# A change to a kernel

A Trainium2 kernel in raw Bass for eight cores. Each change is traced through the code before it is run; then its result is given, and at the end why.

## The inputs

From the reference program:

~~~python
D_MODEL = 1024
BATCH = 1
SEQ = 512
DEPTH = 1
CHUNK = 64
Q_BLOCK = 128
HEAD_DIM = 64
N_HEADS_FOX = D_MODEL // (2 * HEAD_DIM)
N_HEADS_DIFF = D_MODEL // (2 * HEAD_DIM)
FOX_WIDTH = N_HEADS_FOX * HEAD_DIM
DIFF_WIDTH = N_HEADS_DIFF * HEAD_DIM
MIX_WIDTH = FOX_WIDTH + DIFF_WIDTH
DIFF_HALF = HEAD_DIM // 2
IN_PROJ_WIDTH = 3 * FOX_WIDTH + N_HEADS_FOX + 3 * DIFF_WIDTH
REL_BUCKETS = 32
REL_MAX_DIST = 128
PLE_DIM = 256
PEER_HEADS = 8
PEER_N_KEYS = 128
PEER_N_EXPERTS = PEER_N_KEYS * PEER_N_KEYS
PEER_KEY_DIM = 256
PEER_TOPK = 16
PEER_TOKEN_BLOCK = 128
EPS = 1e-6
NEG_INF = -1e30
kernel_name = "fox_diffattn_peer_hybrid_layer"
_drawn_inputs = setup_inputs
def setup_inputs(seed: int = 0) -> dict:
    key = jax.random.key(seed)
    ks = jax.random.split(key, 32)
    nrm = lambda k, shape, scale: jax.random.normal(k, shape, jnp.float32) * scale
    gain = lambda k, shape: 1.0 + 0.1 * jax.random.normal(k, shape, jnp.float32)
    return {
        "x": nrm(ks[0], (BATCH, SEQ, D_MODEL), 1.0),
        "p": nrm(ks[1], (DEPTH, BATCH, SEQ, PLE_DIM), 1.0),
        "mix_norm": gain(ks[2], (DEPTH, D_MODEL)),
        "w_in": nrm(ks[3], (DEPTH, D_MODEL, IN_PROJ_WIDTH), D_MODEL ** -0.5),
        "b_f": 3.0 + 0.5 * jax.random.normal(ks[4], (DEPTH, N_HEADS_FOX), jnp.float32),
        "fox_q_gain": gain(ks[5], (DEPTH, HEAD_DIM)),
        "fox_k_gain": gain(ks[6], (DEPTH, HEAD_DIM)),
        "diff_q_gain": gain(ks[7], (DEPTH, DIFF_HALF)),
        "diff_k_gain": gain(ks[8], (DEPTH, DIFF_HALF)),
        "lambda_q1": nrm(ks[9], (DEPTH, DIFF_HALF), 0.1),
        "lambda_k1": nrm(ks[10], (DEPTH, DIFF_HALF), 0.1),
        "lambda_q2": nrm(ks[11], (DEPTH, DIFF_HALF), 0.1),
        "lambda_k2": nrm(ks[12], (DEPTH, DIFF_HALF), 0.1),
        "diff_sub_gain": gain(ks[13], (DEPTH, HEAD_DIM)),
        "rel_bias_table": nrm(ks[14], (REL_BUCKETS, N_HEADS_DIFF), 0.5),
        "w_out": nrm(ks[15], (DEPTH, MIX_WIDTH, D_MODEL), MIX_WIDTH ** -0.5),
        "peer_norm": gain(ks[16], (DEPTH, D_MODEL)),
        "peer_w_query": nrm(ks[17], (DEPTH, D_MODEL, PEER_HEADS * PEER_KEY_DIM), D_MODEL ** -0.5),
        "peer_sub_keys": nrm(ks[18], (DEPTH, PEER_HEADS, 2, PEER_N_KEYS, PEER_KEY_DIM // 2),
                             (PEER_KEY_DIM // 2) ** -0.5),
        "peer_expert_in": nrm(ks[19], (DEPTH, PEER_N_EXPERTS, D_MODEL), D_MODEL ** -0.5),
        "peer_expert_out": nrm(ks[20], (DEPTH, PEER_N_EXPERTS, D_MODEL), 0.5),
        "ple_norm": gain(ks[21], (DEPTH, D_MODEL)),
        "ple_w_gate": nrm(ks[22], (DEPTH, D_MODEL, D_MODEL), D_MODEL ** -0.5),
        "ple_w_proj": nrm(ks[23], (DEPTH, PLE_DIM, D_MODEL), PLE_DIM ** -0.5),
    }
def setup_inputs(seed=0):
    import zlib
    import numpy as np
    out = dict(_drawn_inputs(seed))
    spreads = {}
    factors = {'lambda_q2': 3.573, 'ple_norm': 3.442}
    for name, (base, spread) in spreads.items():
        noise = np.random.default_rng([zlib.crc32(name.encode()), seed]).standard_normal(out[name].shape)
        drawn = base * np.exp(spread * noise) if base else spread * noise
        out[name] = __import__('jax').numpy.asarray(drawn.astype(out[name].dtype))
    for name, factor in factors.items():
        out[name] = (out[name] * factor).astype(out[name].dtype)
    return out
~~~

## The kernel

This version passes the check below. Parts that the changes do not touch are left out, as marked.

~~~python
from contextlib import ExitStack
import numpy as np
import concourse.bass as bass
from concourse import mybir
ALU = mybir.AluOpType
ACT = mybir.ActivationFunctionType
AX_X = mybir.AxisListType.X
F32 = mybir.dt.float32
F32R = mybir.dt.float32r
U32 = mybir.dt.uint32
CORES = 8
P = 128
SEQ = 512
D = 1024
OWN = SEQ // CORES
# ... lines 16 to 21 left out
TILES = SEQ // P
CHUNKS = D // P
HEAD = 64
HALF = HEAD // 2
HEADS = 8
PAIRS = HEADS // 2
# ... lines 28 to 30 left out
NEAR = MAX_DIST + OWN
# ... lines 32 to 39 left out
STEPS = HEADS // 2
ROUNDS = HEADS // QUARTERS
QUERY_BYTES = CHUNKS * 4 * KEY_DIM * 4
# ... lines 43 to 51 left out
UNITS = TILES + 2 * PAIRS + TILES
K_UNIT = TILES
VD_UNIT = TILES + 2 * PAIRS
BLOCKS = 16
K_BLOCK, VD_BLOCK = 4, 12
RAW_RING, SPLIT_RING = 3, 5
DVE_BLOCKS = (0, 1, 2, 3)
P_RING = 4
LOW_AT = 32
IDENT, MEAN64, MEAN32, SAME, IDENT2, IOTA, TURN = 0, 128, 256, 384, 512, 576, 592
CONST_COLS = 720
def slot(b):
    return (b - BLOCKS) % SPLIT_RING - 1 if (b - BLOCKS) % SPLIT_RING else SPLIT_RING - 1
def layer(nc, x_t, x, x_own_t, x_own, consts, own_masks, rows8, cols, peer_rows, lambdas, b_f, bucket_hot, rel_table,
          w_blocks, w_forget, w_q, w_out, w_query, sub_keys, experts, w_gate, w_proj, p_t, out,
          rel_flat):
    with ExitStack() as whole:
        def sem(name):
            return whole.enter_context(nc.semaphore(name))
        at = [(nc.sbuf_base + 31) // 32 * 32]
        def sb(name, shape, dtype=F32):
            size = int(np.prod(shape[1:])) * 4
            t = nc.alloc_sbuf_tensor_at(name, shape, dtype, offset=at[0])
            at[0] += (size + 31) // 32 * 32
            assert at[0] <= nc.sbuf_usable_end, (name, at[0] - nc.sbuf_usable_end)
            return t
        def sb_at(name, shape, offset, end, dtype=F32):
            size = int(np.prod(shape[1:])) * 4
            assert offset + size <= end, (name, offset + size - end)
            return nc.alloc_sbuf_tensor_at(name, shape, dtype, offset=offset)
# ... lines 82 to 88 stand in the diff
        col = sb("col", [P, 24])
        QF_G, KF_G, QD_G, KD_G, SUB_G = 0, 1, 2, 3, 4
        OWN_G = (8, 16)
        small = sb("small", [P, 76])
# ... lines 93 to 96 left out
        eps, sign = small[:, 64:65], small[:, 65:66]
# ... lines 98 to 100 left out
        inv = sb("inv", [P, 12])
        early_at = at[0]
        w_query0 = sb("w_query0", [P, CHUNKS, 2, 2 * KEY_DIM])
        early_end = at[0]
# ... lines 105 to 111 stand in the diff
        x_dup1 = sb_at("x_dup1", [P, D], sk_at, at[0])
        c_rows = sb_at("c_rows", [P, SEQ], sk_at, at[0], F32R)
        hot_raw = sb_at("hot_raw", [LOW_AT + HEADS, PAIRS * P], early_at + 7 * SEQ * 4, early_end)
        e_rows = sb_at("e_rows", [P, SEQ], early_at + 7 * SEQ * 4, early_end, F32R)
        head_hot = sb_at("head_hot", [P, PAIRS, P], sk_at + SEQ * 4, at[0], F32R)
        own_c = sb_at("own_c", [HEADS, 2, OWN], sk_at + 2 * SEQ * 4, at[0])
        rel_sb = sb_at("rel_sb", [P, REL_COLS // P, HEADS], sk_at + 2 * SEQ * 4 + P * 4, at[0])
        own_forward = sb_at("own_forward", [P, HEADS], sk_at + 2 * SEQ * 4 + P * 8, at[0])
        late_at = at[0]
        nT_hi = sb("nT_hi", [P, CHUNKS, SEQ], F32R)
        nT_lo = sb("nT_lo", [P, CHUNKS, SEQ], F32R)
# ... lines 123 to 126 left out
        near_bias = sb("near_bias", [P, NEAR, HEADS])
# ... lines 128 to 130 left out
        w_f_parts = sb_at("w_f_parts", [P, CHUNKS, P], w_p_at, at[0], F32R)
        gate_at = at[0]
        f_mask = sb("f_mask", [P, SEQ])
        q_hot = sb("q_hot", [P, 2 * PAIRS, P])
        kT = sb("kT", [P, 2, SEQ])
        k_sq_at = at[0]
        k_sq = sb("k_sq", [P, SEQ])
        k_lo = sb_at("k_lo", [P, SEQ], k_sq_at, at[0], F32R)
        k_hi = sb("k_hi", [P, SEQ], F32R)
        mean_hi = sb("mean_hi", [P, 2, P], F32R)
        k_ri = sb("k_ri", [P, SEQ])
# ... lines 142 to 144 left out
        v_sb = sb("v_sb", [P, TILES, FOX_WIDTH])
        p_at = at[0]
        p_sb = sb("p_sb", [P, P_RING, SEQ])
        lam_tmp = sb_at("lam_tmp", [P, 64], p_at, at[0])
        lam_row = sb_at("lam_row", [P, 4 * HALF], p_at + 256, at[0])
        w_f = sb_at("w_f", [P, CHUNKS, HEADS], p_at + 1024, at[0])
        bf = sb_at("bf", [HEADS, 1], p_at + 2048, at[0])
        hot = sb_at("hot", [BUCKETS, REL_COLS], p_at + 2080, at[0])
        table = sb_at("table", [BUCKETS, HEADS], p_at + 2080 + REL_COLS * 4, at[0])
        mean_diag = sb_at("mean_diag", [P, TILES, P], p_at + 3 * SEQ * 4, at[0])
        pT_at = at[0]
        pT = sb("pT", [P, PAIRS, TILES, P])
        q_sq = sb_at("q_sq", [P, 512], pT_at + 2048, at[0])
# ... lines 158 to 164 stand in the diff
        x_raw = sb("x_raw", [P, CHUNKS, X_AT + SEQ])
        x_sb = sb("x_sb", [P, TILES, D])
        wq_sb = sb_at("wq_sb", [P, CHUNKS, D], wide_at, at[0])
        w_o = sb_at("w_o", [P, CHUNKS, D], wide_at, at[0])
        end = at[0]
        at[0] = late_at
        w_query_late = sb("w_query_late", [P, STEPS - 2, CHUNKS, 2, 2 * KEY_DIM])
        turned_ring = sb_at("turned_ring", [P, 2 * (STEPS - 2), 2 * D], late_at, at[0])
        w_g_late = sb("w_g_late", [P, CHUNKS - EARLY_GATES, D])
# ... lines 174 to 181 left out
        w_query1 = sb("w_query1", [P, CHUNKS, 2, 2 * KEY_DIM])
        query_ring = sb_at("query_ring", [P, 2, 2 * D], at[0] - QUERY_BYTES, at[0])
        w_query_of = [w_query0, w_query1] + [w_query_late[:, k] for k in range(STEPS - 2)]
        w_g_first = sb_at("w_g_first", [P, D], bias_at, w_p_at)
# ... lines 186 to 221 left out
        small_in, x_in = sem("small_in"), [sem(f"x_in{i}") for i in range(TILES)]
# ... lines 223 to 225 left out
        wquery_in = [sem(f"wquery_in{k}") for k in range(STEPS)]
        sk_in, own_in, wg_in, ple_in = sem("sk_in"), sem("own_in"), sem("wg_in"), sem("ple_in")
        mask_in, late_in = sem("mask_in"), sem("late_in")
        rel_moved, bias_ready = sem("rel_moved"), sem("bias_ready")
        filled, eps_ready = sem("filled"), sem("eps_ready")
        ones_ready = sem("ones_ready")
        x_sq, x_mean, x_ln, x_ri, own_ri = sem("x_sq"), sem("x_mean"), sem("x_ln"), sem("x_ri"), sem("own_ri")
        own_ps = sem("own_ps")
# ... lines 234 to 240 stand in the diff
        f_done, f_step, c_ready, c_moved = sem("f_done"), sem("f_step"), sem("c_ready"), sem("c_moved")
        f_low = sem("f_low")
        rel_ps, rel_out = sem("rel_ps"), sem("rel_out")
        lam_step, lam_exp, scaled = sem("lam_step"), sem("lam_exp"), sem("scaled")
        proj_done, v_out = sem("proj_done"), sem("v_out")
        q_sums = sem("q_sums")
        q_ps, q_step, q_rt, q_turned, q_ready = sem("q_ps"), sem("q_step"), sem("q_rt"), sem("q_turned"), sem("q_ready")
        k_squared, k_mean, k_ln, k_inv, k_ready = (sem("k_squared"), sem("k_mean"), sem("k_ln"), sem("k_inv"),
# ... lines 249 to 251 left out
        s_done, s_far, s_max, s_neg, s_shift = sem("s_done"), sem("s_far"), sem("s_max"), sem("s_neg"), sem("s_shift")
        p_ready, t_inv, diag_ready = sem("p_ready"), sem("t_inv"), sem("diag_ready")
        pT_done, pT_ready, o_done, o_out = sem("pT_done"), sem("pT_ready"), sem("o_done"), sem("o_out")
# ... lines 255 to 269 left out
        gate_ps, gated, lifted, added, stored = sem("gate_ps"), sem("gated"), sem("lifted"), sem("added"), sem("stored")
        OUT_BANKS, MS_BANKS, TURN_BANKS, DUP_BANK, QY_BANKS = (6, 1), (7, 5), (2, 3), 3, (4, 5)
        QYT_BANK, Y_BANKS, GATE_BANKS, PLE_BANK = 6, (7, 4), (0, 1), 6
        S_BANKS, PT_BANK, PROJ_BANK, MEAN_BANK, O_BANK = (0, 1), 2, 4, 6, 7
# ... lines 274 to 282 stand in the diff
        TURNED_ORDER = (0, 2, 4, 6, 1, 3, 5, 7)
        PICKS_FROM = (0, 1, 8) + tuple(range(TOPK, PICKS, TOPK))
        COPY_AT = (14, 18)
        CHOOSE_AT = (10, 24)
# ... lines 287 to 291 left out
        def low_made(engine, b):
            if b in DVE_BLOCKS:
                engine.wait_ge(dve_lo_made, b + 2)
            else:
                engine.wait_ge(lo_made, b - K_BLOCK + 1)
        def slot_free(engine, b):
            if b < K_BLOCK - 1:
                engine.wait_ge(vf_part, b + 1)
            else:
                engine.wait_ge(proj_done, TILES if b < K_BLOCK else K_UNIT + b - K_BLOCK + 1)
        def quarter(r):
            return slice(r * GROUP, (r + 1) * GROUP)
        def columns(r):
            return slice(r * QUARTER_D, (r + 1) * QUARTER_D)
# ... lines 306 to 313 left out
        with nc.Block("layer") as block:
            @block.sync
            def _(sp):
                def load_block(b):
                    if b >= RAW_RING:
                        low_made(sp, b - RAW_RING)
                    sp.dma_start(w_raw[:, b % RAW_RING, :], w_blocks[b]).then_inc(raw_in[b % RAW_RING], 16)
# ... lines 321 to 327 left out
                def load_first_query(first, last):
                    sp.dma_start(w_query0[:, first:last].rearrange("p c s n -> p (c s n)"),
                                 w_query[0][:, first * 4 * KEY_DIM:last * 4 * KEY_DIM]).then_inc(wquery_in[0], 16)
                def load_keys(rnd):
                    half = ROUNDS * QUARTERS * KEYS
                    sp.dma_start(sk[:, rnd].rearrange("p s c n -> p (s c n)"),
                                 sub_keys[:, rnd * half:(rnd + 1) * half]).then_inc(sk_in, 16)
                def load_out_weights(k):
                    sp.dma_start(w_o[:, 2 * k:2 * k + 2, :],
                                 w_out.rearrange("(c p) n -> p c n", p=P)[:, 2 * k:2 * k + 2, :]).then_inc(wo_in[k], 16)
# ... lines 338 to 343 left out
                load_block(1)
# ... lines 345 to 347 left out
                load_block(2)
                load_turned(4, 6, 8)
                load_block(3)
                sp.dma_start(con[:], consts).then_inc(con_in, 16)
                sp.dma_start(fz[:, 5, :], rows8[:, 0:SEQ]).then_inc(small_in, 16)
                sp.dma_start(bf[:], b_f).then_inc(small_in, 16)
                for i in range(TILES):
# ... lines 355 to 357 left out
                for at_row in (0, LOW_AT):
                    sp.dma_start(hot_raw[at_row:at_row + HEADS, :], rows8[:, SEQ:]).then_inc(small_in, 16)
                load_block(K_BLOCK)
# ... lines 361 to 364 left out
                sp.wait_ge(n_lo, CHUNKS)
                sp.wait_ge(n_own_ready, 1)
                for k in range(2):
                    load_query_weights(k)
                load_block(K_BLOCK + 1)
                sp.wait_ge(x_sq, TILES)
# ... lines 371 to 390 stand in the diff
                    if b == K_BLOCK + 8:
                        sp.dma_start(w_p[:], w_proj.rearrange("(c p) n -> p c n", p=P)).then_inc(ple_in, 16)
# ... lines 393 to 410 stand in the diff
                sp.wait_ge(proj_done, UNITS)
                for k in range(2, STEPS):
                    sp.dma_start(w_query_late[:, k - 2].rearrange("p c s n -> p (c s n)"),
                                 w_query[k]).then_inc(wquery_in[k], 16)
# ... lines 415 to 420 left out
            def _(pool):
# ... lines 422 to 424 left out
                nc.gpsimd.memset(q_hot[:], 0.0).then_inc(filled, 1)
                nc.gpsimd.memset(sign[0:OWN], 1.0).then_inc(filled, 1)
# ... lines 427 to 441 left out
                low_part(K_BLOCK)
                pool.wait_ge(con_in, 16)
                nc.gpsimd.tensor_copy(mean_hi[:].rearrange("p m q -> p (m q)"),
                                      con[:, MEAN64:MEAN32 + P]).then_inc(hot_ready, 1)
# ... lines 446 to 448 left out
                pool.wait_ge(hot_ready, 2)
                nc.gpsimd.memset(e_rows[:].bitcast(F32), 0.0).then_inc(e_zero, 1)
                low_part(K_BLOCK + 1)
# ... lines 452 to 462 stand in the diff
                        low_part(b)
                pool.wait_ge(h_ps, 2)
                for j in range(PICKS):
# ... lines 466 to 469 left out
                    elif j >= FIRST_RING:
# ... lines 471 to 482 left out
            def _(pe):
# ... lines 484 to 488 left out
                def value_chunk(c):
                    b, s = c // 2, slice(c % 2 * 512, (c % 2 + 1) * 512)
# ... lines 491 to 496 left out
                    if c < CHUNKS - 1:
                        for i in range(TILES):
                            product(i, nT_hi, hi, c == 0, False)
                        pe.wait_ge(n_lo, c + 1)
                        for i in range(TILES):
# ... lines 502 to 522 left out
                def turn_means():
                    pe.wait_ge(ones_ready, 1)
                    pe.wait_ge(mean_turn, TILES)
# ... lines 526 to 529 left out
                def wide_chunk(u, c):
# ... lines 531 to 542 left out
                    pe.wait_ge(lo_made, b - K_BLOCK + 1)
# ... lines 544 to 549 left out
                    else:
                        i = u % TILES
# ... lines 552 to 557 left out
                def narrow(bank, width, chunks, weight, stationary, n_chunks=CHUNKS, first=0):
                    for c in chunks:
                        for half in range(2):
                            t = nc.tensor.matmul(banks[half * OWN:(half + 1) * OWN, bank, 0:width], stationary(c),
                                                 weight(c, half), start=(c == first), stop=(c == n_chunks - 1))
                    return t
                def key_means(n):
# ... lines 565 to 574 left out
                    nc.tensor.matmul(banks[:, MEAN_BANK, :], mean, k_lo[:], start=False, stop=True).then_inc(k_mean, 1)
                def pair_scores(n):
                    if n < PAIRS:
# ... lines 578 to 581 left out
                        if n == 0:
                            pe.wait_ge(hot_ready, 2)
                            pe.wait_ge(c_moved, 5)
                            pe.wait_ge(q_ready, 6)
                        nc.tensor.matmul(banks[:, S_BANKS[n % 2], :], q_hot[:, n, :], keys, start=True, stop=False)
                        nc.tensor.matmul(banks[:, S_BANKS[n % 2], :], head_hot[:, n, :], c_rows[:], start=False, stop=True).then_inc(s_done, 1)
                        return
                    pe.wait_ge(s_max, score_of(n))
# ... lines 590 to 617 stand in the diff
                    at_col = n * OWN
                    for i in tiles:
                        for g in range(2):
                            s = slice(g * OWN, (g + 1) * OWN)
                            t = nc.tensor.matmul(banks[s, O_BANK, at_col:at_col + OWN],
                                                 v_sb[:, i, m * P + g * HEAD:m * P + (g + 1) * HEAD], pT[:, m, i, s],
                                                 start=(first and i == 0), stop=(i == TILES - 1), skip_group_check=True)
                    if last:
                        t.then_inc(o_done, 1)
                def fox_values(n):
                    pe.wait_ge(pT_ready, n + 1)
                    pe.wait_ge(v_out, TILES)
                    if n == 0:
                        pe.wait_ge(q_ready, 6)
                    times_values(n, range(TILES), True, True)
                def diff_values(i):
                    pe.wait_ge(pT_ready, 2 * PAIRS)
                    pe.wait_ge(v_out, TILES + i + 1)
                    if i == 0:
                        pe.wait_ge(o_out, 1)
                    for n in range(PAIRS, 2 * PAIRS):
                        times_values(n, [i], n == PAIRS, i == TILES - 1 and n == 2 * PAIRS - 1)
                def queries():
# ... lines 641 to 646 left out
                    t.then_inc(q_ps, 1)
                def turn_queries():
# ... lines 649 to 651 left out
                    for j in range(PAIRS):
                        t = nc.tensor.transpose(banks[:, QT_BANK, j * P:(j + 1) * P], q_tok[:, j * P:(j + 1) * P], ident)
# ... lines 654 to 660 left out
                def own_forget():
                    pe.wait_ge(c_ready, 4)
                    nc.tensor.matmul(banks[:, C_BANK, 0:HEADS], own_c[:].rearrange("g a t -> g (a t)"),
                                     con[0:HEADS, IDENT:IDENT + HEADS], start=True, stop=True).then_inc(c_moved, 1)
                    pe.wait_ge(c_moved, 2)
                    nc.tensor.matmul(banks[:, C_BANK, 0:HEADS], con[OWN:P, TURN:TURN + P], own_forward[OWN:P, :],
                                     start=True, stop=True).then_inc(c_moved, 1)
                def own_inverse_rms():
                    pe.wait_ge(con_in, 16)
                    pe.wait_ge(x_ri, 1)
                    nc.tensor.matmul(banks[:, REL_BANK, 0:1], con[OWN:P, TURN:TURN + P], rstd[OWN:P, TILES - 1:TILES],
                                     start=True, stop=True).then_inc(own_ps, 1)
                between = {}
                def after(u, c, step, *args):
                    between.setdefault((u, c), []).append((step, args))
                after(K_UNIT, 1, turn_means)
                after(K_UNIT, 3, own_inverse_rms)
                after(K_UNIT, 7, queries)
                after(K_UNIT, 7, key_means, 0)
                after(K_UNIT + 1, 5, own_forget)
                after(K_UNIT + 2, 1, turn_queries)
                for n in range(2 * PAIRS):
                    u = K_UNIT + n
                    if n:
                        after(u + 1, 3, key_means, n)
                    if n == 0:
                        after(u + 2, 5, pair_scores, n)
                        after(u + 3, 1, turn_weights, n)
                        after(u + 3, 6, fox_values, n)
                    elif n < PAIRS:
                        after(u + 2, 0, pair_scores, n)
                        after(u + 2, 6, turn_weights, n)
# ... lines 693 to 701 stand in the diff
                    forget_chunk(c)
                    if c == 1:
                        distances()
                for u in range(K_UNIT, UNITS):
                    for c in range(CHUNKS):
# ... lines 707 to 709 left out
                def by_quarters(bank, chunks, weight, stationary, first, last, at_col=0, width=QUARTER_D):
                    for c in chunks:
                        for r in range(QUARTERS):
                            t = nc.tensor.matmul(banks[quarter(r), bank, at_col:at_col + width], stationary(c),
                                                 weight(c, r), start=(c == first), stop=(c == last))
                    return t
                def project_out(g, chunks):
                    return by_quarters(OUT_BANKS[g], chunks, lambda c, r: w_o[:, c, columns(r)],
                                       lambda c: oT[:, c, g * GROUP:(g + 1) * GROUP], 0, CHUNKS - 1)
# ... lines 719 to 721 left out
                diff_values(TILES - 1)
# ... lines 723 to 727 left out
                nc.tensor.matmul(banks[:, PROJ_BANK, 0:PAIRS * OWN], con[:, MEAN64:MEAN64 + P],
# ... lines 729 to 735 left out
                def own_mean(k):
                    pe.wait_ge(m_sq, k + 1)
                    nc.tensor.matmul(banks[:, MS_BANKS[k // GROUPS], k:k + 1], con[:, SAME:SAME + P],
                                     own_ssq[:, k:k + 1], start=True, stop=True).then_inc(m_ps, 1)
                def turn_own(k):
                    if k == GROUPS:
                        pe.wait_ge(dup_out, 4)
                    for j in range(2):
                        pe.wait_ge(h_ready, 2 * k + j + 1)
                        if k:
                            pe.wait_ge(own_T, 2 * k + j - 1)
                        nc.tensor.transpose(banks[:, TURN_BANKS[j], 0:P], h[:, k % GROUPS, j * P:(j + 1) * P],
                                            ident).then_inc(own_turned, 1)
                def own_chunk(g, c):
# ... lines 750 to 756 stand in the diff
                    for j in range(2):
                        pe.wait_ge(own_T, 2 * g + j + 1)
                        t = by_quarters(QY_BANKS[k % 2], range(j, CHUNKS, 2),
                                        lambda c, r: w_query_of[2 * rnd + r // 2][:, c, r % 2, :],
                                        lambda c: own_chunk(g, c), 0, CHUNKS - 1)
                    t.then_inc(qy_ps, 1)
                def turn_query(k):
# ... lines 764 to 766 left out
                    for c in range(2):
                        t = nc.tensor.transpose(banks[:, QYT_BANK, c * P:(c + 1) * P],
                                                q_own[:, k % 2, c * P:(c + 1) * P], ident)
                    t.then_inc(qy_turned, 1)
                def query_scores(k):
# ... lines 772 to 775 left out
                    elif k == 1:
                        pe.wait_ge(h_ready, 4)
                    for c in range(2):
                        for r in range(QUARTERS):
                            t = nc.tensor.matmul(banks[quarter(r), S_BANKS[k % 2], c * KEYS:(c + 1) * KEYS],
# ... lines 781 to 783 left out
                def copy_tokens(g, half):
# ... lines 785 to 789 left out
                    for part in range(2):
# ... lines 791 to 793 left out
                        nc.tensor.matmul(banks[:, DUP_BANK, part * QUARTER_D:(part + 1) * QUARTER_D],
                                         con[quarter(r), SAME:SAME + P], n_sb[quarter(r), g, :], start=True,
# ... lines 796 to 863 left out
            def _(act):
# ... lines 865 to 921 left out
                def key_squares(n):
                    act.wait_ge(proj_done, K_UNIT + n + 1)
                    if n:
                        act.wait_ge(k_mean, n)
                    for squares in (k_sq, k_hi):
                        nc.scalar.activation(squares[:], banks[:, PROJ_BANK + n % 2, :], ACT.Square).then_inc(k_squared, 1)
                def key_inverse(n):
                    act.wait_ge(k_mean, n + 1)
# ... lines 930 to 934 left out
                def key_high_rows(n):
                    act.wait_ge(k_ready, n + 1)
                    if n > PAIRS:
                        act.wait_ge(s_done, score_of(n))
                    for g in range(2):
                        s = slice(g * HEAD, (g + 1) * HEAD)
                        nc.scalar.copy(k_parts[s, g, :], kT[s, n % 2, :]).then_inc(k_high_rows, 1)
# ... lines 942 to 962 left out
                act.wait_ge(o_done, PAIRS + 1)
# ... lines 964 to 979 left out
                def query_out(k):
# ... lines 981 to 994 left out
                    nc.scalar.copy(scores[:, k].rearrange("p c n -> p (c n)"),
                                   banks[:, S_BANKS[k % 2], 0:2 * KEYS]).then_inc(sc_out, 1)
# ... lines 997 to 1046 left out
            def _(dve):
# ... lines 1048 to 1052 left out
                def value_out(t, u):
                    dve.wait_ge(proj_done, u + 1)
                    if t == 0:
                        dve.wait_ge(x_ri, 1)
                    if t >= TILES:
                        dve.wait_ge(o_done, PAIRS)
                    bank = PROJ_BANK + u % 2 if t >= TILES else VF_BANKS[t]
                    nc.vector.tensor_scalar(v_sb[:, t % TILES, :], banks[:, bank, :], rstd[:, t % TILES:t % TILES + 1],
                                            None, ALU.mult).then_inc(v_out, 1)
# ... lines 1062 to 1091 left out
                dve.wait_ge(x_sq, TILES)
                nc.vector.tensor_scalar(mean_eps, ssq, 1.0 / D, EPS, ALU.mult, ALU.add).then_inc(x_mean, 1)
# ... lines 1094 to 1103 left out
                dve.wait_ge(e_zero, 1)
# ... lines 1105 to 1113 left out
                nc.vector.tensor_tensor(fz[:, 0, :], banks[0:HEADS, F_BANK, :], fz[:, 3, :], ALU.add).then_inc(f_step, 1)
# ... lines 1115 to 1119 left out
                nc.vector.tensor_scalar(fz[:, 3, :], fz[:, 0, :], bf[:, 0:1], 0.0, ALU.add, ALU.min).then_inc(f_step, 1)
                nc.vector.tensor_scalar(col[:, QF_G:QF_G + 1], col[:, QF_G:QF_G + 1], col[:, KF_G:KF_G + 1],
                                        HEAD ** -0.5, ALU.mult, ALU.mult).then_inc(scaled, 1)
# ... lines 1123 to 1130 left out
                for j in range(2):
                    nc.vector.tensor_reduce(lam[:, j:j + 1], lam_tmp[:, 32 * j:32 * j + 32], AX_X,
                                            ALU.add).then_inc(lam_step, 1)
# ... lines 1134 to 1140 left out
                nc.vector.tensor_tensor_scan(fz[:, 2, :], fz[:, 0, :], fz[:, 3, :], 0.0, ALU.mult,
                                             ALU.add).then_inc(f_step, 1)
# ... lines 1143 to 1149 left out
                for half in range(2):
                    nc.vector.tensor_copy(own_c[:, half, :], fz[:, 2, OWN_AT:SEQ]).then_inc(c_ready, 1)
                dve.wait_ge(c_moved, 1)
                nc.vector.tensor_copy(own_forward[:], banks[:, C_BANK, 0:HEADS]).then_inc(c_moved, 1)
                dve.wait_ge(c_moved, 3)
                for half in range(2):
                    s = slice(half * OWN, (half + 1) * OWN)
                    nc.vector.tensor_copy(c_col[s, :], banks[s, C_BANK, half:HEADS:2]).then_inc(c_moved, 1)
                dve.wait_ge(q_ps, 1)
# ... lines 1159 to 1163 left out
                nc.vector.tensor_reduce(q_ms[0:OWN, 0, 0:8], q_sq[0:OWN].rearrange("p (g d) -> p g d", d=HEAD), AX_X,
                                        ALU.add).then_inc(q_sums, 1)
                nc.vector.tensor_reduce(q_ms[OWN:P, 0, :], q_sq[OWN:P].rearrange("p (g d) -> p g d", d=HALF), AX_X,
                                        ALU.add).then_inc(q_sums, 1)
                dve.wait_ge(q_sums, 2)
                nc.vector.tensor_scalar(q_ms[0:OWN, 1, :].rearrange("p (g a) -> p g a", a=2),
                                        q_ms[0:OWN, 0, 0:8].unsqueeze(2).to_broadcast([OWN, 8, 2]), 1.0 / HEAD, None,
# ... lines 1171 to 1178 left out
                def sign_of_tiles():
# ... lines 1180 to 1182 left out
                    nc.vector.tensor_scalar(sign[OWN:P], lam[OWN:P, 4:5], -LAMBDA_INIT, None,
                                            ALU.add).then_inc(lam_step, 1)
                def spread_queries():
# ... lines 1186 to 1189 left out
                    for g in range(2):
                        s = slice(g * HEAD, (g + 1) * HEAD)
                        nc.vector.tensor_scalar(q_hot[s, 0:PAIRS, g * OWN:(g + 1) * OWN], turned_q[s, :, 0:OWN],
                                                col[s, QF_G:QF_G + 1], None, ALU.mult).then_inc(q_ready, 1)
                    for r in range(4):
                        s, m = slice(r * HALF, (r + 1) * HALF), r % 2
                        nc.vector.tensor_scalar(q_hot[s, PAIRS:, m * OWN:(m + 1) * OWN], turned_q[s, :, OWN:P],
                                                col[s, QD_G:QD_G + 1], None, ALU.mult).then_inc(q_ready, 1)
                def key_norm(n):
                    dve.wait_ge(k_inv, n + 1)
                    if 2 <= n < PAIRS + 2:
                        dve.wait_ge(s_done, n - 1)
                    nc.vector.tensor_tensor(kT[:, n % 2, :], banks[:, PROJ_BANK + n % 2, :], k_ri[:],
                                            ALU.mult).then_inc(k_ready, 1)
                def split_queries(part):
                    dve.wait_ge(q_ready, 6)
                    for g in range(2) if part == 0 else ():
                        s = slice(g * HEAD, (g + 1) * HEAD)
                        nc.vector.tensor_copy(q_high[s, g], q_hot[s, PAIRS:, :]).then_inc(q_parts, 1)
                    if part:
# ... lines 1210 to 1216 stand in the diff
                    for g in range(2):
                        s, other = slice(g * HEAD, (g + 1) * HEAD), slice((1 - g) * HEAD, (2 - g) * HEAD)
                        dve.wait_ge(k_high_rows, 2 * (n - PAIRS) + g + 1)
                        nc.vector.tensor_tensor(k_parts[other, g, :], kT[s, n % 2, :], k_parts[s, g, :].bitcast(F32),
                                                ALU.subtract).then_inc(k_low_rows, 1)
                def score_max(n, g):
                    s = score_of(n, g)
# ... lines 1224 to 1230 stand in the diff
                        dve.wait_ge(bias_ready, n - PAIRS + 1)
                    if not fox_pair:
                        near = near_bias[:, :, 2 * (n - PAIRS) + g]
                        farthest = far_top[:, s % P_RING:s % P_RING + 1]
                        nc.vector.tensor_tensor_reduce(out=p_sb[:, s % P_RING, 0:FAR], in0=banks[:, S_BANKS[g], 0:FAR],
                                                       in1=d_mask[:, 0:FAR], scale=1.0, scalar=LOWEST, op0=ALU.add,
                                                       op1=ALU.max, accum_out=farthest).then_inc(s_far, 1)
                        nc.vector.tensor_tensor_reduce(out=p_sb[:, s % P_RING, FAR:], in0=banks[:, S_BANKS[g], FAR:],
                                                       in1=near, scale=1.0, scalar=LOWEST, op0=ALU.add,
# ... lines 1240 to 1245 left out
                    nc.vector.tensor_tensor_reduce(out=p_sb[:, s % P_RING, :], in0=banks[:, S_BANKS[n % 2], :],
                                                   in1=f_mask[:], scale=1.0, scalar=LOWEST, op0=ALU.add, op1=ALU.max,
                                                   accum_out=top[:, s:s + 1]).then_inc(s_max, 1)
                    dve.wait_ge(s_max, s + 1)
                    nc.vector.tensor_scalar(shift0[:, n:n + 1], top[:, s:s + 1], c_col[:, n:n + 1], -1.0, ALU.add,
                                            ALU.mult).then_inc(s_neg, 1)
                    dve.wait_ge(s_neg, n + 1)
                    nc.vector.tensor_tensor(shift[:, s:s + 1], shift0[:, n:n + 1], c_col[:, n:n + 1],
                                            ALU.add).then_inc(s_shift, 1)
                def weight_diag(n, g):
# ... lines 1256 to 1258 left out
                    dve.wait_ge(p_ready, s + 1)
                    nc.vector.reciprocal(inv[:, s:s + 1], total[:, s:s + 1]).then_inc(t_inv, 1)
                    dve.wait_ge(t_inv, s + 1)
                    if n < PAIRS:
# ... lines 1263 to 1278 stand in the diff
                                          banks[:, O_BANK, 0:PAIRS * OWN]).then_inc(o_out, 1)
                def pair_weights(n):
                    for g in range(tiles_of(n)):
                        score_max(n, g)
                    for g in range(tiles_of(n)):
                        weight_diag(n, g)
# ... lines 1285 to 1288 left out
                key_norm(1)
                pair_weights(0)
                weights_out(0)
                split_queries(0)
# ... lines 1293 to 1310 stand in the diff
                nc.vector.scalar_tensor_tensor(out=oT[:, PAIRS:, :].rearrange("p n t -> p (n t)"),
                                               in0=banks[:, O_BANK, PAIRS * OWN:], scalar=col[:, SUB_G:SUB_G + 1],
                                               in1=o_sq[:].rearrange("p n t -> p (n t)"), op0=ALU.mult,
                                               op1=ALU.mult).then_inc(sub_done, 1)
                def lift(k, bank):
                    for j in range(2):
                        half = h[:, k % GROUPS, j * P:(j + 1) * P]
                        nc.vector.tensor_tensor(half, half, banks[:, bank, j * P:(j + 1) * P],
                                                ALU.add).then_inc(h_ready, 1)
# ... lines 1320 to 1340 left out
                def choose(k):
# ... lines 1342 to 1346 left out
                    def each(op, after=(0, 0)):
                        done = []
                        for c in range(2):
                            if after[c]:
                                dve.wait_ge(top_step, after[c])
# ... lines 1352 to 1354 left out
                    def decode(first, last, side):
# ... lines 1356 to 1372 left out
                        nc.vector.scalar_tensor_tensor(out=idx[:, k * TOPK + first:k * TOPK + last], in0=key[:, 0, 0:n],
                                                       scalar=float(KEYS), in1=key[:, 1, 0:n], op0=ALU.mult,
                                                       op1=ALU.add).then_inc(idx_ready, 1)
                        if k == STEPS - 1:
                            dve.wait_ge(idx_ready, STEPS + 2)
                            for part in range(2):
                                nc.vector.tensor_scalar(idx_parts[:, part:part + 1], idx[:, PICKS - 1:], 2, part,
                                                        ALU.mult, ALU.add).then_inc(idx_ready, 1)
# ... lines 1381 to 1458 left out
                def embedded(g):
# ... lines 1460 to 1463 left out
                    nc.vector.tensor_tensor(res[:, g], gate[:, g], h[:, g], ALU.add).then_inc(added, 1)
# ... lines 1465 to 1513 left out
def kernel(x, p, mix_norm, w_in, b_f, fox_q_gain, fox_k_gain, diff_q_gain, diff_k_gain, lambda_q1,
# ... lines 1515 to 1561 left out
    for core in range(CORES):
# ... lines 1563 to 1565 left out
        arrays = dict(shared, x=rolled, x_t=np.concatenate([gains, rolled.T], axis=1).reshape(CHUNKS, P, X_AT + SEQ),
                      x_own_t=tokens[own][::-1].T.reshape(CHUNKS, P, OWN).transpose(1, 0, 2).reshape(P, -1),
                      x_own=by_quarters(tokens[own][::-1]),
                      own_masks=masks, rows8=rows, p_t=embeds[own][::-1].T)
        in_maps.append({f"in_{name}": np.ascontiguousarray(arrays[name]) for name in _PARTS})
    nc = bacc.Bacc("TRN2", target_bir_lowering=False, num_devices=CORES)
    args = [nc.dram_tensor(f"in_{name}", in_maps[0][f"in_{name}"].shape, F32, kind="ExternalInput").ap()
            for name in _PARTS]
    args.append(nc.dram_tensor("out", (P, HALF_D), F32, kind="ExternalOutput").ap())
    args.append(nc.dram_tensor("rel_flat", (REL_COLS, HEADS), F32).ap())
# ... lines 1576 to 1580 left out
~~~

## The check

Each version is built for the chip and then run in the instruction-level simulator with its race detector on. The run must end, and the outputs must be finite and agree with the reference within bounds. A version can fail by a data race, a semaphore race, a deadlock, NaN or inf, wrong values, a read of memory that it has not written, or a refusal by the build. The simulator fills memory that was never written with NaN and refuses most reads of bytes that still belong to an earlier tile.

## Change 1, to the kernel above

~~~diff
--- before.py
+++ after.py
@@ -82,7 +82,6 @@
         banks = whole.enter_context(nc.psum_tensor("banks", [P, 8, 512], F32))
         con = sb("con", [P, CONST_COLS])
         ident = con[:, IDENT:IDENT + P]
-        ident2 = con[:, IDENT2:IDENT2 + OWN]
         ident4 = con[:, SAME:SAME + GROUP]
         h = sb("h", [P, GROUPS, QUARTER_D])
         peer_row = sb("peer_row", [P, QUARTER_D])
@@ -105,7 +104,7 @@
         fz = sb_at("fz", [HEADS, 6, SEQ], early_at, early_end)
         k_parts = sb_at("k_parts", [P, 2, SEQ], early_at, early_end, F32R)
         q_high = sb_at("q_high", [P, 2, PAIRS, P], early_at + 2 * SEQ * 4, early_end, F32R)
-        q_low = sb_at("q_low", [P, PAIRS, P], early_at + 4 * SEQ * 4, early_end, F32R)
+        q_low = sb_at("q_low", [P, 2, PAIRS, P], early_at + 4 * SEQ * 4, early_end, F32R)
         d_mask = sb_at("d_mask", [P, SEQ], early_at + 6 * SEQ * 4, early_end)
         sk_at = at[0]
         sk = sb("sk", [P, ROUNDS, QUARTERS, 2, KEYS])
@@ -158,7 +157,6 @@
         q_tok = sb_at("q_tok", [P, 512], pT_at + 4096, at[0])
         n_own = sb_at("n_own", [P, CHUNKS, OWN], pT_at + 6144, at[0])
         q_ms = sb_at("q_ms", [P, 4, 16], pT_at, at[0])
-        diag = sb("diag", [P, 2, OWN])
         oT = sb("oT", [P, 2 * PAIRS, OWN])
         o_sq = sb_at("o_sq", [P, PAIRS, OWN], pT_at, at[0])
         wide_at = at[0]
@@ -234,7 +232,7 @@
         mean_turn, mean_rows, row_ri, eps_rows = sem("mean_turn"), sem("mean_rows"), sem("row_ri"), sem("eps_rows")
         n_hi, n_lo, n_own_ready = sem("n_hi"), sem("n_lo"), sem("n_own_ready")
         vf_part, f_abs, warmed = sem("vf_part"), sem("f_abs"), sem("warmed")
-        e_zero = sem("e_zero")
+        e_zero, q_zero, d_in = sem("e_zero"), sem("q_zero"), sem("d_in")
         wf_hi, wf_lo = sem("wf_hi"), sem("wf_lo")
         hi_made, lo_made = sem("hi_made"), sem("lo_made")
         dve_lo_made = sem("dve_lo_made")
@@ -274,9 +272,9 @@
         F_BANK, Q_BANK, C_BANK, QT_BANK = 0, 1, 0, 7
         VF_BANKS, ROW_BANK, REL_BANK = (4, 5, 2, 3), 7, 1
         BLOCKS_BESIDE = {0: (6, 7), 1: (8,), 2: (9,), 3: (10,), 4: (11,), 5: (12, 13), 6: (14, 15)}
-        EARLY_CHUNK = 5
         WARM_UP = 12
-        SCORE_AT, TURN_AT = 4, 1
+        SCORE_AT, TURN_AT = 3, 7
+        BIAS_AT = 3
         LIFT_GROUP, TURN_GROUP, MEAN_GROUP = 2, 3, 4
         EMBED_BEFORE = (PICKS - 7, PICKS - 6)
         GATES_BEFORE = range(PICKS - 5, PICKS - 1)
@@ -371,20 +369,22 @@
                 for k in range(2, 4):
                     load_query_weights(k)
                 load_block(K_BLOCK + 2)
+                load_block(K_BLOCK + 3)
                 sp.dma_start(f_mask[:], own_masks[0]).then_inc(mask_in, 16)
-                sp.dma_start(d_mask[:], own_masks[1]).then_inc(mask_in, 16)
+                load_block(K_BLOCK + 4)
+                sp.wait_ge(q_ps, 1)
+                load_block(K_BLOCK + 5)
                 sp.wait_ge(rel_moved, 16)
                 for half in range(2):
                     windows = bass.AP(rel_flat.tensor, 0, [[HEADS, OWN], [1, NEAR * HEADS]])
                     sp.dma_start(near_bias[half * OWN:(half + 1) * OWN].rearrange("p n g -> p (n g)"),
                                  windows).then_inc(rel_moved, 16)
-                load_block(K_BLOCK + 3)
-                load_block(K_BLOCK + 4)
+                sp.dma_start(d_mask[:], own_masks[1]).then_inc(d_in, 16)
+                load_out_weights(0)
                 for r in range(QUARTERS):
                     sp.dma_start(peer_row[quarter(r)], peer_rows[r].partition_broadcast(GROUP)).then_inc(late_in, 16)
                 sp.dma_start(h[:].rearrange("p g n -> p (g n)"), x_own).then_inc(late_in, 16)
-                sp.wait_ge(q_ps, 1)
-                for b in range(K_BLOCK + 5, BLOCKS):
+                for b in range(K_BLOCK + 6, BLOCKS):
                     load_block(b)
                     if b < K_BLOCK + 9:
                         load_out_weights(b - K_BLOCK - 5)
@@ -393,18 +393,16 @@
                         sp.dma_start(p_sbT[:], p_t.rearrange("(c p) n -> p c n", p=P)).then_inc(ple_in, 16)
                         sp.wait_ge(c_moved, 5)
                         load_keys(1)
-                        load_first_query(EARLY_CHUNK, EARLY_CHUNK + 1)
-                sp.wait_ge(s_done, PAIRS)
-                load_keys(0)
                 low_made(sp, BLOCKS - 1)
                 sp.dma_start(w_query1[:, first_chunks:].rearrange("p c s n -> p (c s n)"),
                              w_query[1][:, first_chunks * 4 * KEY_DIM:]).then_inc(wquery_in[1], 16)
+                sp.wait_ge(k_mean, 2 * PAIRS)
+                load_keys(0)
                 sp.wait_ge(proj_done, VD_UNIT)
                 sp.dma_start(w_query1[:, 0:first_chunks].rearrange("p c s n -> p (c s n)"),
                              w_query[1][:, 0:first_chunks * 4 * KEY_DIM]).then_inc(wquery_in[1], 16)
                 sp.wait_ge(s_max, 3 * PAIRS)
-                load_first_query(0, EARLY_CHUNK)
-                load_first_query(EARLY_CHUNK + 1, CHUNKS)
+                load_first_query(0, CHUNKS)
                 gates = w_gate.rearrange("(c p) n -> p c n", p=P)
                 sp.dma_start(w_g_first[:], gates[:, 0, :]).then_inc(wg_in, 16)
                 sp.dma_start(w_g_early[:], gates[:, 1:EARLY_GATES, :]).then_inc(wg_in, 16)
@@ -452,11 +450,15 @@
                 for n in range(2 * PAIRS):
                     pool.wait_ge(k_squared, 2 * n + 2)
                     nc.gpsimd.tensor_tensor(k_lo[:], k_sq[:], k_hi[:].bitcast(F32), ALU.subtract).then_inc(k_low, 1)
-                    if 1 <= n <= PAIRS:
-                        if n == 1:
+                    if n == 1:
+                        pool.wait_ge(c_moved, 5)
+                        nc.gpsimd.memset(q_low[:].bitcast(F32), 0.0).then_inc(q_zero, 1)
+                    if BIAS_AT <= n < BIAS_AT + PAIRS:
+                        if n == BIAS_AT:
                             pool.wait_ge(rel_moved, 48)
-                            pool.wait_ge(mask_in, 32)
-                        heads = near_bias[:, :, 2 * n - 2:2 * n]
+                            pool.wait_ge(d_in, 16)
+                        m = n - BIAS_AT
+                        heads = near_bias[:, :, 2 * m:2 * m + 2]
                         nc.gpsimd.tensor_tensor(heads, heads, d_mask[:, FAR:].unsqueeze(2).to_broadcast([P, NEAR, 2]),
                                                 ALU.add).then_inc(bias_ready, 1)
                     for b in BLOCKS_BESIDE.get(n, ()):
@@ -590,28 +592,25 @@
                     pe.wait_ge(q_parts, 6)
                     m = n - PAIRS
                     for g in range(2):
-                        s = slice(g * HEAD, (g + 1) * HEAD)
                         pe.wait_ge(k_low_rows, 2 * m + g + 1)
                         nc.tensor.matmul(banks[:, S_BANKS[g], :], q_high[:, g, m, :], k_parts[:, g, :], start=True,
                                          stop=False)
-                        nc.tensor.matmul(banks[:, S_BANKS[g], :], q_low[s, m, :], k_parts[s, g, :], start=False,
+                        nc.tensor.matmul(banks[:, S_BANKS[g], :], q_low[:, g, m, :], k_parts[:, g, :], start=False,
                                          stop=True).then_inc(s_done, 1)
                 def turn_weights(n):
-                    if n >= 2:
+                    if n >= PAIRS:
+                        pe.wait_ge(pT_ready, n)
+                    elif n >= 2:
                         pe.wait_ge(pT_ready, n - 1)
                     else:
                         pe.wait_ge(v_out, TILES)
                     for g in range(tiles_of(n)):
                         s = score_of(n, g)
+                        bank = PT_BANK + (n % 2 if n < PAIRS else g)
                         pe.wait_ge(diag_ready, s + 1)
                         for i in range(TILES):
-                            weights_of = p_sb[:, s % P_RING, i * P:(i + 1) * P]
-                            if n < PAIRS:
-                                t = nc.tensor.transpose(banks[:, PT_BANK + n % 2, i * P:(i + 1) * P], weights_of, ident)
-                            else:
-                                out_at = i * P + g * OWN
-                                t = nc.tensor.matmul(banks[:, PT_BANK + n % 2, out_at:out_at + OWN], weights_of,
-                                                     diag[:, s % 2, :], start=True, stop=True)
+                            t = nc.tensor.transpose(banks[:, bank, i * P:(i + 1) * P], p_sb[:, s % P_RING, i * P:(i + 1) * P],
+                                                    ident)
                         t.then_inc(pT_done, 1)
                 def times_values(n, tiles, first, last):
                     m = n % PAIRS
@@ -693,9 +692,9 @@
                         after(u + 3, 0, fox_values, n)
                     else:
                         after(u + 2, SCORE_AT, pair_scores, n)
-                        after(u + 3, TURN_AT, turn_weights, n)
-                after(VD_UNIT + 2, 5, diff_values, 0)
-                after(VD_UNIT + 3, 0, diff_values, 1)
+                        after(u + 2, TURN_AT, turn_weights, n)
+                after(VD_UNIT + 2, 0, diff_values, 0)
+                after(VD_UNIT + 2, 6, diff_values, 1)
                 after(VD_UNIT + 3, 5, diff_values, 2)
                 for c in range(CHUNKS):
                     value_chunk(c)
@@ -750,7 +749,7 @@
                     return n2T[:, g, c % 2, quarter(c // 2)]
                 def query_step(k):
                     g, rnd = k // ROUNDS, k % ROUNDS
-                    pe.wait_ge(wquery_in[2 * rnd], 16 if rnd else 48)
+                    pe.wait_ge(wquery_in[2 * rnd], 16 if rnd else 64)
                     pe.wait_ge(wquery_in[2 * rnd + 1], 16 if rnd else 32)
                     if k >= 2:
                         pe.wait_ge(qy_out, k - 1)
@@ -1210,7 +1209,8 @@
                         g = part - 1
                         s, other = slice(g * HEAD, (g + 1) * HEAD), slice((1 - g) * HEAD, (2 - g) * HEAD)
                         dve.wait_ge(q_parts, 2)
-                        nc.vector.tensor_tensor(q_low[s], q_hot[s, PAIRS:, :], q_high[s, g].bitcast(F32),
+                        dve.wait_ge(q_zero, 1)
+                        nc.vector.tensor_tensor(q_low[s, g], q_hot[s, PAIRS:, :], q_high[s, g].bitcast(F32),
                                                 ALU.subtract).then_inc(q_parts, 1)
                         nc.vector.tensor_copy(q_high[other, g], q_high[s, g].bitcast(F32)).then_inc(q_parts, 1)
                 def key_low_rows(n):
@@ -1224,7 +1224,7 @@
                     fox_pair = n < PAIRS
                     dve.wait_ge(s_done, s + 1)
                     if s == 0:
-                        dve.wait_ge(mask_in, 32)
+                        dve.wait_ge(mask_in, 16)
                     if s >= P_RING:
                         dve.wait_ge(pT_done, s - P_RING + 1)
                     if not fox_pair and g == 0:
@@ -1263,16 +1263,19 @@
                         nc.vector.tensor_scalar(p_sb[:, s % P_RING, :], p_sb[:, s % P_RING, :], inv[:, s:s + 1], None,
                                                 ALU.mult).then_inc(diag_ready, 1)
                         return
-                    if s >= PAIRS + 2:
-                        dve.wait_ge(pT_done, s - 1)
-                    nc.vector.tensor_scalar(diag[:, s % 2, :], ident2, inv[:, s:s + 1], sign[:], ALU.mult,
-                                            ALU.mult).then_inc(diag_ready, 1)
+                    nc.vector.tensor_scalar(p_sb[:, s % P_RING, :], p_sb[:, s % P_RING, :], inv[:, s:s + 1], sign[:],
+                                            ALU.mult, ALU.mult).then_inc(diag_ready, 1)
                 def weights_out(n):
                     dve.wait_ge(pT_done, score_of(n, tiles_of(n) - 1) + 1)
-                    if n >= PAIRS:
-                        dve.wait_ge(o_done, n - PAIRS + 1)
-                    nc.vector.tensor_copy(pT[:, n % PAIRS].rearrange("p i t -> p (i t)"),
-                                          banks[:, PT_BANK + n % 2, :]).then_inc(pT_ready, 1)
+                    if n < PAIRS:
+                        nc.vector.tensor_copy(pT[:, n].rearrange("p i t -> p (i t)"),
+                                              banks[:, PT_BANK + n % 2, :]).then_inc(pT_ready, 1)
+                        return
+                    dve.wait_ge(o_done, n - PAIRS + 1)
+                    for g in range(2):
+                        turned = banks[:, PT_BANK + g, :].rearrange("p (i a t) -> p i t a", a=2, t=OWN)
+                        t = nc.vector.tensor_reduce(pT[:, n - PAIRS, :, g * OWN:(g + 1) * OWN], turned, AX_X, ALU.add)
+                    t.then_inc(pT_ready, 1)
                 def fox_out():
                     dve.wait_ge(o_done, PAIRS)
                     nc.vector.tensor_copy(oT[:, 0:PAIRS, :].rearrange("p n t -> p (n t)"),
@@ -1293,18 +1296,17 @@
                 for n in range(2, 2 * PAIRS):
                     pair_weights(n - 1)
                     key_norm(n)
-                    if n >= PAIRS:
-                        key_low_rows(n)
                     weights_out(n - 1)
                     if n < PAIRS:
                         split_queries(n - 1)
                     if n == PAIRS + 1:
                         fox_out()
+                    if n >= PAIRS:
+                        key_low_rows(n)
+                pair_weights(2 * PAIRS - 1)
                 value_out(TILES, VD_UNIT)
-                pair_weights(2 * PAIRS - 1)
-                value_out(TILES + 1, VD_UNIT + 1)
                 weights_out(2 * PAIRS - 1)
-                for t in range(2, TILES):
+                for t in range(1, TILES):
                     value_out(TILES + t, VD_UNIT + t)
                 dve.wait_ge(sub_ri, 1)
                 dve.wait_ge(scaled, 3)
~~~

### Trace

1. Hunks in order.
- `ident2` view removed.
- `q_low` grows from `[P, PAIRS, P]` to `[P, 2, PAIRS, P]` at the same offset.
- `diag` removed, 2*64*4 = 512 bytes less.
- New semaphores `q_zero`, `d_in`.
- `EARLY_CHUNK` removed; `SCORE_AT, TURN_AT` 4,1 -> 3,7; `BIAS_AT = 3`.
- SP: block loads reordered, `wait_ge(q_ps, 1)` moved earlier, `d_mask` now on `d_in`, `load_out_weights(0)` moved out of the loop, which starts at `K_BLOCK + 6`.
- SP tail: early-chunk load gone, `load_keys(0)` behind `k_mean`, first query load now a single call.
- Pool: memset of `q_low`, bias work at n = 3..6.
- PE: low-part matmul over 128 partitions; weights turned by transposes into banks 2 and 3; schedule moved.
- PE: `wquery_in[2 * rnd]` threshold for round 0 goes 48 -> 64.
- DVE: `q_low[s, g]`, `mask_in` 16, `p_sb` scaled in place, `tensor_reduce` in `weights_out`, loop order.

2. Space of `q_low`. It needs 2*4*128*4 = 4096 bytes from early_at + 8192, so it ends at early_at + 12288, where `d_mask` begins (6*512*4 = 12288). There is no overlap with `d_mask`, `q_high` (4096..8192) or `hot_raw`/`e_rows` (14336 up). It does overlap `fz[:, 4]` and `fz[:, 5]` on partitions 0..7. The memset follows `pool.wait_ge(c_moved, 5)`; counts 4 and 5 are DVE copies behind the forget chain, which ends in the `own_c` copies of `fz[:, 2]`. Some `fz` readers are in left-out lines, but the printed ones all stand before those copies.

3. Is `q_low` fully written before the PE reads 128 partitions of it? Pool zeroes all of it at n = 1 and increments `q_zero`. DVE waits `q_zero` 1, then writes `q_low[s, g]` with g = 0 and 1. PE waits `q_parts` 6 = 2 + 2 + 2. For g = 0, rows 0..63 hold the low part against `k_parts` high rows, and rows 64..127 are zero against low rows that `pe.wait_ge(k_low_rows, 2 * m + g + 1)` covers. The product equals the old one. DVE inputs `q_hot[s]` and `q_high[s, g]` both start at partition 0 or both at 64, so the Trainium skill's "VectorE: DVE Perf Modes" quadrant hazard does not arise. Closed.

4. Bias. `near_bias` has two DMAs after `rel_moved` 16, giving 48, and Pool waits 48 and `d_in` 16. At n = 3 m = 0, columns 0:2; at n = 6 m = 3, columns 6:8. That makes four increments, and `score_max(4, 0)` waits for `bias_ready` 1. `mask_in` now has one DMA, 16, matching its wait. Closed.

5. SP order. `q_ps` comes from `queries` at (K_UNIT, 7), which is unit 4 on block 4. Before that wait SP loads blocks 6, 7 and 8; block 8 waits for the low part of block 5, made by Pool before its n loop. Block 9 waits for low part 6, beside n = 0, after `k_squared` 2. No cycle. `load_out_weights` is called with 0, then with 1, 2, 3 for b = 10, 11, 12, each once. The write into `w_o`, which shares bytes with `wq_sb`, comes after `q_ps`. `load_keys(0)` overwrites `c_rows` and `head_hot`, whose last reader `pair_scores(3)` sits at (K_UNIT + 5, 0), ahead of `key_means(7)` at (K_UNIT + 8, 3). The TensorE page says matmuls complete in program order, so `k_mean` 8 covers it.

6. Turning. `s = score_of` gives 0..3, then 4..11. For n = 4, `pe.wait_ge(pT_ready, 4)` means banks 2 and 3 have been emptied of pairs 2 and 3; for n = 5 it waits for 5; for n = 7 for 7. Columns i*128 + a*64 + t are rearranged to `p i t a` and summed over a, giving [P, 4, 64], equal to `pT[:, m, :, g*64:...]`. Signs and inverses stand on the `p_sb` rows, so the sum is what `diag` gave. The reduce has one PSUM input and an SBUF output, which is legal. Only the second reduce increments `pT_ready`; the PSUM page calls VectorE's queue strict FIFO. Reuse of `p_sb` slots stays behind `pT_done`.

7. Does the new order cycle? PE runs `turn_weights(n-1)` at (K_UNIT+n+1, 7), then `pair_scores(n)` at (K_UNIT+n+2, 3). DVE does `weights_out(n-1)` before `key_low_rows(n)`, so the supplier comes first. At n = 5 `fox_out` needs `o_done` 4 from (K_UNIT+6, 0), before `pair_scores(5)` at (K_UNIT+7, 3). At the end `turn_weights(7)` is at (K_UNIT+9, 7), before `diff_values(0)` at (VD_UNIT+2, 0), and `value_out(TILES)` precedes `weights_out(7)`. `diff_values(1)` needs `v_out` 6, supplied from unit VD_UNIT+1. Closed, except for the left-out bank waits in `wide_chunk`.

8. Query weights. `load_first_query` issues one DMA: `.then_inc(wquery_in[0], 16)`. Before the change there were three calls (chunk 5, chunks 0..4, chunks 6..7), giving 48, and the wait was 48. Now the early call is gone, and the other two are replaced by `load_first_query(0, CHUNKS)`, giving 16. The wait became `pe.wait_ge(wquery_in[2 * rnd], 16 if rnd else 64)`. Could another increment make up 48? `wquery_in[1]` gets its own two DMAs (32, matching its wait), and the late loop uses k from 2. A left-out increment of `wquery_in[0]` would already have raised the old total past its wait of 48 for a complete load. Even granting one, the change removes two increments while the threshold rises by 16.

9. Consequence. `query_step(0)` has g = 0, rnd = 0, so PE waits for 64 on a semaphore that stops at 16. The SP DMA itself is reached: the last wait ahead of it is for `s_max` 12, which DVE supplies. PE never issues the query products, `qy_ps` never rises, and `query_scores`, `choose` and the output path stay behind it.

10. Weighing. The riskiest other accesses, the `q_low` memset over `fz` and the reuse of banks 2 and 3, are closed by `c_moved` 5 and by `pT_ready`. The unsatisfiable count at `query_step(0)` is certain on every schedule, and nothing found earlier in the run stops it before that. The forecast is a hang: PE waits for `wquery_in[0]` at 64 when only 16 ever arrives.

Verdict before the run: it deadlocks (chance of passing: 2 in 100).

### Result

The version deadlocked.

~~~text
DeadlockException: Deadlock detected!
simulate(): machine quiescent with 17 timeline(s) still parked — deadlock:
  core 0 I-1503: parked on SemWait { wait: SyncWait { sync_type: semaphore, id: 126, ant_name: Some("wquery_in0"), wait_mode: sem_ge_imm, wait_value: Some(64), wait_reg: None }, receive_overhead_ns: 12 }
  core 0 I-2410: parked on SemWait { wait: SyncWait { sync_type: semaphore, id: 221, ant_name: Some("qy_ps"), wait_mode: sem_ge_imm, wait_value: Some(1), wait_reg: None }, receive_overhead_ns: 4 }
  core 0 I-246: parked on SemWait { wait: SyncWait { sync_type: semaphore, id: 253, ant_name: Some("added"), wait_mode: sem_ge_imm, wait_value: Some(1), wait_reg: None }, receive_overhead_ns: 0 }
  core 0 I-2972: parked on SemWait { wait: SyncWait { sync_type: semaphore, id: 225, ant_name: Some("sc_ps"), wait_mode: sem_ge_imm, wait_value: Some(1), wait_reg: None }, receive_overhead_ns: 7 }
[cut]
~~~

## Trying a fix

Step 8 found it. I-1503, parked on `wquery_in0` at 64, is the wait in `query_step(0)`; `load_first_query(0, CHUNKS)` supplies one DMA's 16. I-2410, on `qy_ps` at 1, stands behind it. The threshold must be 16 for both rounds; splitting the load again would only manufacture counts.

~~~diff
--- before.py
+++ after.py
@@ -750,5 +750,5 @@
                 def query_step(k):
                     g, rnd = k // ROUNDS, k % ROUNDS
-                    pe.wait_ge(wquery_in[2 * rnd], 16 if rnd else 64)
+                    pe.wait_ge(wquery_in[2 * rnd], 16)
                     pe.wait_ge(wquery_in[2 * rnd + 1], 16 if rnd else 32)
                     if k >= 2:
~~~

One whole-tensor load gives exactly 16, so the wait now passes only when all of `w_query0` has landed; `wquery_in[2]` still waits for 16 and `wquery_in[1]` for its two DMAs, 32. No space or buffer changes. The remaining risk is a left-out increment of `wquery_in[0]`, or a second fault beyond the parked queries; the old total of 48 from three printed calls speaks against the first. Chance of passing: 91 in 100.

The patched version passed the check.

The pass confirms that 16 is reached and is enough for round 0, and that no later fault shows in the simulator; the patched version was not run on a chip. The patch cures the fault: the threshold equals the one load's increment. It gives up nothing, since the merged load and the rest of the change stay. The lines of the patch were tested alone against the failing version.

## Why change 1 failed

The deciding rule comes from the code's arithmetic: a wait must not exceed the sum of the increments that can reach it. Before the change, three calls of 16 met a wait of 48 exactly.

One DMA now carries all eight chunks, and the Trainium skill's "DMA: Bandwidth & Descriptors" states that the full 16 means all the data has landed. A chip would be harmed by the failing version too: "Debugging Trainium Hangs" lists unsatisfiable semaphore waits as a cause of hangs.

The trace in hindsight. Steps 8 and 9 decided it and hold: the count in step 8, and the place of the stall at `query_step(0)` in step 9.

One step is false in a detail. Step 7 says "PE runs `turn_weights(n-1)` at (K_UNIT+n+1, 7)". For n = 4 that is pair 3, scheduled by `after(u + 2, 6, turn_weights, n)`, so at (K_UNIT+5, 6). It still precedes `pair_scores(4)` at (K_UNIT+6, 3).

The score numbers in step 6, the bank waits in step 7 and the readers of `fz` in step 2 rested partly on left-out lines. The pass of the patched version shows no fault there in the simulator and settles nothing about the chip. The trace named no second fault, and the run shows none.

To carry over. When a change merges or removes DMA calls that raise a semaphore, recount its calls times 16 and compare the total with every wait on that semaphore, especially a wait edited in the same change.
